# A change to a kernel

A Trainium2 kernel in raw Bass. Each change is traced through the code before it is run; then its result is given, and at the end why.

## The inputs

From the reference program:

~~~python
D_MODEL = 1024
BATCH = 1
SEQ = 1024
DEPTH = 1
D_MIX = D_MODEL
POOL_WINDOWS = (2, 4, 8, 16)
POOL_GROUPS = len(POOL_WINDOWS)
POOL_CH = 64
POOL_WIDTH = POOL_GROUPS * POOL_CH
MAX_WIN = max(POOL_WINDOWS)
HGRN_WIDTH = D_MIX - POOL_WIDTH
HGRN_HEAD_DIM = 128
HGRN_HEADS = HGRN_WIDTH // HGRN_HEAD_DIM
CHUNK = 64
D_FF = 4 * D_MODEL
RMS_EPS = 1e-5
IN_WIDTH = POOL_WIDTH + 4 * HGRN_WIDTH
GRID_W = 64
NA_HEADS = 8
NA_HEAD_DIM = 64
D_ATTN = NA_HEADS * NA_HEAD_DIM
NA_KH = 8
NA_KW = 16
Q_BLOCK_W = 16
K_BLOCK_W = 2 * NA_KW
N_COL_BLOCKS = GRID_W // Q_BLOCK_W
CONV_CH = 512
CONV_K = 31
D_FF_2 = 2816
FFN_CONV_K = 3
D_IN = 3 * D_ATTN + 2 * CONV_CH + 2 * D_MODEL
EPS = 1e-6
NEG = -1e30
_drawn_inputs = setup_inputs
def setup_inputs(seed=0):
    out = dict(first_inputs(seed))
    for name, value in second_inputs(seed + 1).items():
        if name != "x":
            out[name + "_2"] = value
    return out
def setup_inputs(seed=0):
    import zlib
    import numpy as np
    out = dict(_drawn_inputs(seed))
    spreads = {}
    factors = {'b_in_2': 7.935,
     'rpb_2': 7.892,
     'conv_dw_b_2': 8.0,
     'conv_ln_b_2': 21.567,
     'ffn_dw_b_2': 7.827,
     'conv_ln_g_2': 2.672}
    for name, (base, spread) in spreads.items():
        noise = np.random.default_rng([zlib.crc32(name.encode()), seed]).standard_normal(out[name].shape)
        drawn = base * np.exp(spread * noise) if base else spread * noise
        out[name] = __import__('jax').numpy.asarray(drawn.astype(out[name].dtype))
    for name, factor in factors.items():
        out[name] = (out[name] * factor).astype(out[name].dtype)
    return out
~~~

## The kernel

This version passes the check below. Parts that the changes do not touch are left out, as marked.

~~~python
import concourse.bass as bass
from concourse import mybir
from contextlib import ExitStack
F32 = mybir.dt.float32
F32R = mybir.dt.float32r
U32 = mybir.dt.uint32
ACT = mybir.ActivationFunctionType
ALU = mybir.AluOpType
AX = mybir.AxisListType
P = 128
SEQ = 1024
D = 1024
KT = D // P
HALF = 512
BANKS = 8
SQ_SLOTS = 4
POOL_W = 256
POOL_WINDOWS = (2, 4, 8, 16)
POOL_PAD = 16
HEADS = 6
HG_W = HEADS * P
CHUNK = 128
NC = SEQ // CHUNK
LEVELS = 7
# ... lines 25 to 28 left out
NA_HEADS = 8
DH = 64
D_ATTN = NA_HEADS * DH
KH, KW = 8, 16
WIN = KH * GRID_W
PAIRS = NA_HEADS // 2
# ... lines 35 to 37 left out
CONV_CH = 512
CT = CONV_CH // P
CONV_K = 31
# ... lines 41 to 47 left out
MLP_CHUNKS = D_FF // (2 * P)
# ... lines 49 to 51 left out
Q2, K2, V2 = 0, D_ATTN, 2 * D_ATTN
# ... lines 53 to 55 left out
VECTORS = [
# ... lines 57 to 64 left out
COL = {}
# ... lines 66 to 68 left out
        COL[_name] = _at
        _at += _n
T_POOL = 0
T_HEADS = T_POOL + POOL_W // P
T_OUT1 = T_HEADS + 4 * HEADS
T_MLP = T_OUT1 + KT
T_CB = T_MLP + 4 * MLP_CHUNKS
T_PAIRS = T_CB + CT
T_MERGE = T_PAIRS + 4 * PAIRS
# ... lines 78 to 83 stand in the diff
H_FFN = H_MIX2 + KT
SUMS_MIX1 = 0
SUMS_MLP = SUMS_MIX1 + 2 * (KT - 1)
# ... lines 87 to 90 left out
KB = 1024
A_X = BASE
A_HI = A_X + 32 * KB
A_LO = A_HI + 32 * KB
A_RAW = A_LO + 32 * KB
A_WHI = A_RAW + 8 * KB
A_WLO = A_WHI + 8 * KB
A_CONST = A_WLO + 8 * KB
A_ARENA = A_CONST + 9 * KB
A_END = 229344
def two_blocks(nc, dram, out):
    ctx = ExitStack()
    with ctx:
        def sem(name):
            return ctx.enter_context(nc.semaphore(name))
        def at(name, shape, address, dtype=F32):
# ... lines 107 to 109 left out
        h_hi = at("h_hi", [P, KT, SEQ], A_HI, F32R)
        h_lo = at("h_lo", [P, KT, SEQ], A_LO, F32R)
        w_raw = at("w_raw", [P, 2, 1024], A_RAW)
        w_hi = at("w_hi", [P, 2, 1024], A_WHI, F32R)
# ... lines 114 to 116 left out
        cols = at("cols", [P, 4 * P], A_CONST + 1024)
# ... lines 118 to 122 left out
        gain_both, gain_sq, q_bias, out_inv = (
# ... lines 124 to 126 left out
        rinv = at("rinv", [P, SEQ], A_CONST + 5 * KB)
# ... lines 128 to 137 left out
        x_in, stack_rows, rpb_pad, gain_rows = arena(
# ... lines 139 to 191 left out
        psum = ctx.enter_context(nc.psum_tensor("psum", [P, BANKS, HALF], F32))
        def banks(b, n=2):
            return psum[:, b:b + n, :].rearrange("p b t -> p (b t)")
        v_bias = cols[:, COL["b_in_2"] + V2 // P:COL["b_in_2"] + V2 // P + PAIRS]
        def col(name, k=0):
            c = COL[name] + k
            return cols[:, bass.ds(c, 1)] if not isinstance(c, int) else cols[:, c:c + 1]
# ... lines 199 to 201 left out
        weight_loaded = [sem("weight_loaded_0"), sem("weight_loaded_1")]
        weight_split = sem("weight_split")
        weight_hi = sem("weight_hi")
        tile_done = sem("tile_done")
        sp_passed, pool_passed, dve_passed = (sem(f"{e}_passed") for e in ("sp", "pool", "dve"))
# ... lines 207 to 211 left out
        rows_loaded = sem("rows_loaded")
        rows_zeroed = sem("rows_zeroed")
# ... lines 214 to 218 left out
        cols_turned = sem("cols_turned")
        cols_ready = sem("cols_ready")
# ... lines 221 to 229 left out
        mean_log = sem("mean_log")
        rinv_ready = sem("rinv_ready")
        block_rinv1 = sem("block_rinv1")
        block_mean = sem("block_mean")
# ... lines 234 to 237 left out
        x_added = sem("x_added")
# ... lines 239 to 243 left out
        pool_mixed = sem("pool_mixed")
# ... lines 245 to 283 left out
        cb_read = sem("cb_read")
# ... lines 285 to 314 left out
        att_ready = sem("att_ready")
# ... lines 316 to 340 left out
        def columns(w, first):
            v = w.rearrange("(k p) n -> p k n", p=P)
            c = slice(first, first + P) if isinstance(first, int) else bass.ds(first, P)
            return [v[:, 0:4, c], v[:, 4:8, c]]
# ... lines 345 to 362 left out
        def merge_tiles(d):
            gate_a, gate_b = gate_tiles(d + 1)
            return [gate_a, branches(d * P), gate_b]
        def ffn_up(c):
            return [columns(dram["w_up_2"], part + c * 2 * P + j * P) for j in range(2) for part in (0, D_FF2)]
        def ffn_down(c):
            return [rows(dram["w_down_2"], c * 2 * P, j * HALF) for j in range(2)]
        pool_tiles = [columns(w_in, j * P) for j in range(POOL_W // P)]
        def weight_stream(eng, step, begun=False, between=lambda n, i, j: None):
# ... lines 372 to 378 stand in the diff
                 pair_tiles(PAIRS - 1)[2:4]),
                (gate_tiles(0), KT // 2 - 1, lambda i: merge_tiles(i * 2) + merge_tiles(i * 2 + 1),
                 merge_tiles(KT - 2) + [branches((KT - 1) * P)]),
                ([], KT // 2, lambda i: [columns(dram["w_out_2"], i * 2 * P + j * P) for j in range(2)], []),
                (ffn_up(0), FFN_CHUNKS - 1, lambda i: ffn_up(i + 1) + ffn_down(i), ffn_down(FFN_CHUNKS - 1)),
            ]
            n = len(pool_tiles) if begun else 0
            for ahead, count, body, behind in parts:
# ... lines 387 to 389 left out
                if count:
                    size = len(body(0))
                    assert size % 2 == 0 and n % 2 == 0
                    with eng.Fori(0, count) as i:
                        for j, halves in enumerate(body(i)):
# ... lines 395 to 397 left out
                for j, halves in enumerate(behind):
                    step(n, n % 2, halves)
# ... lines 400 to 405 stand in the diff
                if not isinstance(n, int) or n >= 2:
                    sp.wait_ge(weight_split, n - 1)
                    sp.sem_inc(sp_passed, 1)
                for j, half in enumerate(halves):
                    dst = w_raw[:, slot, j * HALF:(j + 1) * HALF]
                    if len(half.shape) == 3:
                        dst = dst.rearrange("p (k n) -> p k n", n=P)
# ... lines 413 to 420 stand in the diff
                         dram["rpb_2"].rearrange("h r c -> (h r) c")).then_inc(rpb_loaded, 16)
            weight_stream(sp, load, begun=True)
            for t in range(KT):
                sp.wait_ge(out_ready, t + 1)
                sp.dma_start(out[0, t * P:(t + 1) * P, :], y_tok[:, t, :]).then_inc(stored, 16)
            sp.wait_ge(stored, 16 * KT)
        @block.gpsimd
        def _(pool):
            pool.memset(stack_rows[:, :, :], 0.0).then_inc(rows_zeroed, 1)
# ... lines 430 to 434 left out
            def split(n, slot, _):
                pool.wait_ge(weight_loaded[slot], arrived(n, slot))
# ... lines 437 to 448 stand in the diff
                    if k >= 2:
                        pool.wait_ge(tap_added, p * (POOL_TAPS - 1) + (k - 1))
# ... lines 451 to 464 left out
        def _(pe):
            def product(n, slot, first_bank, hi, lo, part=range(KT), split=None, halves=range(2)):
                pe.wait_ge(weight_split, n + 1)
                for k in part:
                    if split is not None:
                        pe.wait_ge(*split(k))
                    wh = w_hi[:, slot, k * P:(k + 1) * P]
                    wl = w_lo[:, slot, k * P:(k + 1) * P]
                    for j, (w, a) in enumerate(((wh, hi), (wh, lo), (wl, hi))):
                        for t in halves:
                            last = pe.matmul(psum[:, first_bank + t, :], w, a[:, k, t * HALF:(t + 1) * HALF],
                                             start=(k == 0 and j == 0), stop=(k == KT - 1 and j == 2))
                if part[-1] == KT - 1 and halves[-1] == 1:
                    last.then_inc(tile_done, 1)
            def down(n, slot, first_group, hi, lo, after_group=lambda g: None):
                pe.wait_ge(weight_split, n + 1)
                for g in range(8):
# ... lines 482 to 489 left out
                    last.then_inc(down_done if g < 7 else tile_done, 1)
# ... lines 491 to 499 left out
            def turn(src, dst_bank, tiles, done):
                for c, block_in in enumerate(tiles):
                    last = pe.transpose(psum[:, dst_bank + c // 4, (c % 4) * P:(c % 4 + 1) * P],
                                        block_in, ident[:, :])
                last.then_inc(done, 1)
# ... lines 505 to 508 left out
            def x_in_sbuf(t):
                pe.wait_ge(x_copied, t + 1)
                pe.wait_ge(x_copied_rest, t + 1)
# ... lines 512 to 515 left out
            pe.transpose(psum[:, 7, 0:KT], gain_rows[:, :], ident[0:KT, 0:KT]).then_inc(gain_turned, 1)
# ... lines 517 to 520 left out
            x_in_sbuf(0)
            pool_product(0, 0)
            for t in range(4, KT):
# ... lines 524 to 536 stand in the diff
            def project_q(h, part=range(KT)):
                pe.wait_ge(*((pool_u_ready, 2) if isinstance(h, int) and h == 0 else (zg_ready, h)))
                product(h * 4 + (T_HEADS + 1), 1, 2, h_hi, h_lo, part)
            def project_i(h, part=range(KT)):
                pe.wait_ge(zf_ready, h + 1)
                product(h * 4 + (T_HEADS + 2), 0, 0, h_hi, h_lo, part)
            def project_g(h):
                pe.wait_ge(zq_ready, h + 1)
                product(h * 4 + (T_HEADS + 3), 1, 2, h_hi, h_lo)
            first_half, second_half = range(KT // 2), range(KT // 2, KT)
# ... lines 547 to 555 stand in the diff
                    pe.wait_ge(level_merged, h * (LEVELS + 1) + (l + 2))
                meanwhile[0]()
                pe.wait_ge(o_scaled, h + 1)
                pe.wait_ge(k_ready, h + 1)
                pe.wait_ge(q_ready, h + 1)
                for c in range(NC):
                    last = pe.matmul(psum[:, 6 + c // 4, (c % 4) * P:(c % 4 + 1) * P],
# ... lines 563 to 584 left out
                pe.wait_ge(level_moved, h * LEVELS + LEVELS)
# ... lines 586 to 595 left out
                pe.wait_ge(state_ready, h * (NC - 1) + (NC - 1))
# ... lines 597 to 610 left out
            def between_steps(h):
                return [lambda: project_g(h), lambda: project_f(h + 1),
                        lambda: project_q(h + 1, first_half), lambda: project_q(h + 1, second_half),
                        lambda: project_i(h + 1, range(0, 3)), lambda: project_i(h + 1, range(3, 6)),
                        lambda: project_i(h + 1, [6]), lambda: project_i(h + 1, [7])]
            project_f(0)
            project_q(0)
            project_i(0)
            pe.wait_ge(pool_loaded, 16 * 7)
            for j in range(2):
                pe.wait_ge(pool_p_ready, j + 1)
                for t in range(2):
                    last = pe.matmul(psum[:, 4 + 2 * j + t, :], pool_w[:, j, :],
                                     pool_p[:, j, t * HALF:(t + 1) * HALF], start=True, stop=True)
                last.then_inc(pool_mixed, 1)
            pe.wait_ge(pool_ready, 2)
            with pe.Fori(0, HEADS - 1) as i:
                head(i, between_steps(i))
            def out_tile(n, slot, part):
# ... lines 630 to 638 left out
            def project_out(count, first_tile, first_added):
                with pe.Fori(0, count) as i:
                    for s in range(2):
                        pe.wait_ge(x_added, i * 2 + (first_added + s + 1))
# ... lines 643 to 654 left out
            product(T_MLP, 0, 0, h_hi, h_lo, split=normed(H_MLP))
            sum_features(sq_sum, SUMS_MLP + KT - 1, 4)
            product(T_MLP + 1, 1, 2, h_hi, h_lo)
            with pe.Fori(0, MLP_CHUNKS - 2) as i:
                mlp_up_part(i + 1, i * 4 + (T_MLP + 2))
                mlp_down_part(i, i * 4 + (T_MLP + 4))
            mlp_up_part(MLP_CHUNKS - 1, T_CB - 6)
# ... lines 662 to 674 stand in the diff
                k = slice(first * GRID_W, first * GRID_W + WIN)
                for j, (q, kk) in enumerate(((q_hi, k_hi), (q_hi, k_lo), (q_lo, k_hi))):
                    last = pe.matmul(psum[:, 4 + s % 2, :], q[:, s, :], kk[:, k], start=(j == 0), stop=(j == 2))
# ... lines 678 to 682 left out
            def weigh_values(p, s):
                first, _ = row_window(s)
                pe.wait_ge(prob_t_ready, p * ROWS + (s + 3))
                pe.wait_ge(att_ready, p * 4 + (s // 4 + 3))
                v = v_odd if first % 2 else v_even
                for c in range(4):
# ... lines 689 to 695 stand in the diff
                product(p * 4 + (T_PAIRS + 1), 1, 0, h_hi, h_lo)
                pe.wait_ge(u_read, p + 1)
# ... lines 698 to 703 stand in the diff
                    if s < ROWS:
                        scores(p, s)
                    if s == 1:
                        pe.wait_ge(k_read, p + 1)
                        pe.wait_ge(v_read, p + 1)
                        turn(v_t, 2, [v_t[:, c * P:(c + 1) * P] for c in range(8)], v_tiles_turned)
                        turn(v_t, 0, [v_t[:, c * P + GRID_W:(c + 1) * P + GRID_W] for c in range(7)], v_tiles_turned)
                    if 2 <= s < ROWS + 2:
                        turn_probabilities(p, s - 2)
                    if s == 4:
                        pe.wait_ge(v_tiles_ready, p * 2 + 2)
                    if s >= 4:
# ... lines 716 to 728 stand in the diff
                                                          (1, PAIRS + CT, branch_b, 6, conv_hi, conv_lo)):
                    pe.wait_ge(branch_split, split)
                    pe.wait_ge(read, d + 1)
                    for k in range(4):
                        at_k = slice((4 * branch + k) * P, (4 * branch + k + 1) * P)
                        wh, wl = w_hi[:, slot, at_k], w_lo[:, slot, at_k]
                        for j, (w, a) in enumerate(((wh, hi), (wh, lo), (wl, hi))):
                            for t in range(2):
                                last = pe.matmul(psum[:, bank + t, :], w, a[:, k, t * HALF:(t + 1) * HALF],
                                                 start=(k == 0 and j == 0), stop=(k == 3 and j == 2))
                last.then_inc(tile_done, 1)
            def merge_step(d, n, slot):
# ... lines 741 to 761 stand in the diff
            both_branches(KT - 1, T_OUT2 - 1, 1)
            product(T_OUT2, 0, 0, h_hi, h_lo, split=lambda k: (mix_split, KT + k + 1))
            product(T_OUT2 + 1, 1, 2, h_hi, h_lo)
# ... lines 765 to 800 left out
        def _(act):
            def square(d, first_sum, part=slice(0, SEQ)):
                if d > SQ_SLOTS:
                    act.wait_ge(sq_summed, first_sum + d - SQ_SLOTS)
                dst = sq[:, d % SQ_SLOTS, part] if d else sq_sum[:, part]
                act.activation(dst, x_t[:, d, part], ACT.Square).then_inc(sq_ready, 1)
            def inverse(m, norm, eps):
                act.wait_ge(norm_summed, norm)
                act.activation(rinv[:, :], banks(4), ACT.Ln, scale=1.0 / D, bias=eps[:, :]).then_inc(mean_log, 1)
                act.wait_ge(mean_log, m + 1)
                act.activation(rinv[:, :], rinv[:, :], ACT.Exp, scale=-0.5).then_inc(rinv_ready, 1)
            def hi_part(d, gain, part=slice(0, SEQ)):
# ... lines 813 to 835 stand in the diff
                act.wait_ge(x_turned, 2 * t + 1)
                act.activation(x_t[:, 0:4, t * P:(t + 1) * P],
                               psum[:, x_bank(t), :].rearrange("p (d t) -> p d t", t=P), ACT.Copy).then_inc(x_copied, 1)
# ... lines 839 to 844 left out
            act.activation(first_gain[:, :], psum[:, 7, 0:KT], ACT.Copy).then_inc(gain_ready, 1)
# ... lines 846 to 849 left out
            for t in range(4, KT):
                take_x(t)
# ... lines 852 to 864 stand in the diff
                half = slice(64 * (g % 2), 64 * (g % 2) + 64)
                act.dma_start(pool_w[half, g // 2, half], dram["pool_w"][g, :, :]).then_inc(pool_loaded, 16)
            act.dma_start(col_mask[:, :], dram["c_col_mask"]).then_inc(pool_loaded, 16)
            act.dma_start(pool_inv[:, :, :], dram["c_pool_inv"]).then_inc(pool_loaded, 16)
            act.dma_start(pair_mask[:, :], dram["c_pair_mask"]).then_inc(pool_loaded, 16)
# ... lines 870 to 876 left out
            for j in range(2):
                act.wait_ge(pool_mixed, j + 1)
                act.activation(mix1[:, j, :], banks(4 + 2 * j), ACT.Copy,
                               scale=col("pool_scale", j)).then_inc(pool_ready, 1)
            def mix_hi(d, mix, ready):
                act.wait_ge(*ready)
                act.activation(h_hi[:, d, :], mix[:, d, :], ACT.Copy).then_inc(mix_hi_ready, 1)
            def mix1_hi(d):
                mix_hi(d, mix1, (pool_ready, d + 1) if d < 2 else (y_ready, d))
            def head(h, last):
                def level(l):
                    if l == 0:
                        act.wait_ge(qd_start, h + 1)
                    else:
                        act.wait_ge(level_moved, h * LEVELS + l)
                    if l >= 2:
                        act.wait_ge(level_done, h * (LEVELS + 1) + l)
# ... lines 894 to 913 left out
                if last:
                    act.wait_ge(tile_done, T_OUT1)
# ... lines 916 to 920 left out
                act.activation(v_tok[:, :, :].rearrange("p c v -> p (c v)"), banks(6), ACT.Copy).then_inc(v_ready, 1)
# ... lines 922 to 932 left out
                act.activation(e_t[:, 1, :], banks(6), ACT.Square).then_inc(o_sq, 1)
                act.wait_ge(o_mean, h + 1)
                act.activation(e_t[:, 0, :], banks(4), ACT.Ln, scale=1.0 / P, bias=eps1[:, :]).then_inc(o_log, 1)
                act.wait_ge(o_log, h + 2)
                act.activation(e_t[:, 0, :], e_t[:, 0, :], ACT.Exp, scale=-0.5).then_inc(o_inv, 1)
            with act.Fori(0, HEADS - 1) as i:
                head(i, False)
            head(HEADS - 1, True)
# ... lines 941 to 946 stand in the diff
                for j in range(2):
                    act.wait_ge(act_ready, first + (j + 1))
                    act.activation(hi[:, j, :], a[:, j, :], ACT.Copy).then_inc(act_hi_ready, 1)
            def mlp_square(c):
                for j in range(2):
# ... lines 952 to 965 stand in the diff
            split_activations(mlp_a, mlp_hi, 0, None)
            with act.Fori(0, MLP_CHUNKS - 2) as i:
# ... lines 968 to 973 left out
            act.wait_ge(tile_done, T_CB - 2)
# ... lines 975 to 984 left out
            act.activation(rinv1[:, :], banks(4), ACT.Ln, scale=1.0 / D, bias=eps1[:, :]).then_inc(mean_log, 1)
            act.wait_ge(mean_log, 3)
            act.activation(rinv[:, :], rinv1[:, :], ACT.Exp, scale=-1.0)
            act.activation(rinv1[:, :], rinv1[:, :], ACT.Exp, scale=-0.5).then_inc(block_rinv1, 1)
            act.wait_ge(block_mean, 1)
            act.activation(rinv[:, :], rinv[:, :], ACT.Ln, scale=1.0 / D, bias=eps2[:, :]).then_inc(mean_log, 1)
            act.wait_ge(mean_log, 4)
            act.activation(rinv[:, :], rinv[:, :], ACT.Exp, scale=-0.5).then_inc(rinv_ready, 1)
            for c in range(CT):
                act.wait_ge(cb_read, c + 1)
# ... lines 995 to 1000 left out
            with act.Fori(0, PAIRS) as p:
# ... lines 1002 to 1028 left out
                act.activation(k_hi[:, :], qk32[:, :], ACT.Copy).then_inc(k_hi_ready, 1)
                tap_products([3])
                for s in range(ROWS + 5):
# ... lines 1032 to 1042 left out
                    if 2 <= s < ROWS + 2:
# ... lines 1044 to 1046 left out
                        act.activation(prob_t[:, u % 2, :], psum[:, 6 + u % 2, :], ACT.Copy).then_inc(prob_t_ready, 1)
                    if s in (4, 7, 10, 13):
                        tap_products([4 + (s - 4) // 3])
                    if s >= 5 and (s - 5) % 4 == 3:
# ... lines 1051 to 1059 left out
                        last.then_inc(att_ready, 1)
            act.wait_ge(att_ready, 4 + 4 * PAIRS)
            act.wait_ge(scores_done, ROWS * PAIRS)
            for c in range(PAIRS):
                act.activation(att_hi[:, c, :], att_t[:, c, :], ACT.Copy).then_inc(branch_hi, 1)
            def gate_a(d, slot):
                act.wait_ge(gate_a_read, d + 1)
                act.activation(sig_a[:, slot, :], sig_a[:, slot, :], ACT.Sigmoid, bias=col("b_in_2", d + GA2 // P))\
                   .then_inc(gate_a_ready, 1)
            def gate_b(d):
                act.wait_ge(gate_b_read, d + 1)
                act.activation(sig_b[:, :], sig_b[:, :], ACT.Sigmoid, bias=col("b_in_2", d + GB2 // P))\
                   .then_inc(gate_b_ready, 1)
# ... lines 1073 to 1083 left out
            for c in range(CT):
# ... lines 1085 to 1088 left out
                act.activation(conv_hi[:, c, :], conv_t[:, c, :], ACT.Copy).then_inc(branch_hi, 1)
# ... lines 1090 to 1095 left out
            act.wait_ge(tile_done, T_OUT2 - 1)
            for d in range(KT - 1):
                mix_hi(d, mix2, (merged, d + 2))
            act.wait_ge(tile_done, T_OUT2)
            act.dma_start(x_t[:, :, :].rearrange("p d t -> p (d t)"), x_spill).then_inc(x_back, 16)
            mix_hi(KT - 1, mix2, (merged, KT + 1))
            def ffn_middle(c):
                for j in range(2):
                    for part, buf in enumerate((ffn_gate, ffn_val)):
                        act.wait_ge(ffn_read, c * 4 + (2 + 2 * j + part + 1))
                        act.wait_ge(act_ready, c * 2 + (2 * MLP_CHUNKS + j))
                        k = c * 2 + (part * FT2 + j)
                        act.activation(buf[:, :], ffn_z[:, part, :], ACT.Identity, scale=col("ffn_dw_w_2/1", k),
                                       bias=col("ffn_dw_b_2", k)).then_inc(ffn_mid, 1)
# ... lines 1110 to 1119 left out
            act.wait_ge(tile_done, T_END - 2)
            act.dma_start(out_gain[:, :], bass.AP(dram["norm_f_g_2"].tensor, 0, [[0, P], [1, D]]))\
               .then_inc(out_gain_loaded, 16)
            def take_back(d):
                act.wait_ge(y_turned, d + 1)
                act.activation(y_tok[:, :, d * P:(d + 1) * P], banks(2 * (d % 2)).rearrange("p (t f) -> p t f", f=P),
                               ACT.Copy).then_inc(y_copied, 1)
# ... lines 1127 to 1134 left out
            act.activation(out_inv[:, :], psum[:, 4, 0:KT], ACT.Ln, scale=1.0 / D, bias=eps2[:, :]).then_inc(mean_log, 1)
            act.wait_ge(mean_log, 6)
            act.activation(out_inv[:, :], out_inv[:, :], ACT.Exp, scale=-0.5).then_inc(out_inv_ready, 1)
        @block.vector
        def _(dve):
            dve.sem_inc(down_added, 4)
            dve.sem_inc(x_added, 2)
# ... lines 1142 to 1146 left out
            dve.sem_inc(att_ready, 4)
# ... lines 1148 to 1153 left out
            def add_square(d, first_sum, first_ready, part=slice(0, SEQ)):
                dve.wait_ge(sq_ready, first_ready + d + 1)
                if d >= 2:
                    dve.wait_ge(sq_summed, first_sum + d - 1)
                dve.tensor_tensor(sq_sum[:, part], sq_sum[:, part], sq[:, d % SQ_SLOTS, part], ALU.add).then_inc(sq_summed, 1)
            def lo_part(d, gain, first, part=slice(0, SEQ)):
                dve.wait_ge(h_hi_ready, first + d + 1)
                dve.scalar_tensor_tensor(h_lo[:, d, part], x_t[:, d, part], gain, h_hi[:, d, part].bitcast(F32),
                                         ALU.mult, ALU.subtract).then_inc(h_ready, 1)
            def take_x(t):
                dve.wait_ge(x_turned, 2 * t + 2)
                bank = 2 * t + 1 if t < 4 else 5 + 2 * (t % 2)
# ... lines 1166 to 1175 left out
            for t in range(4, KT):
                take_x(t)
                if t > 4:
                    for d in range(2 * (t - 5), 2 * (t - 5) + 2):
                        if d:
                            add_square(d, SUMS_MIX1, 0, slice(0, HALF))
            for d in range(KT - 2, KT):
                add_square(d, SUMS_MIX1, 0, slice(0, HALF))
# ... lines 1184 to 1194 stand in the diff
            dve.memset(pool_a[:, 0:POOL_PAD], 0.0)
            dve.memset(pool_b[:, 0:POOL_PAD], 0.0).then_inc(pool_step, 1)
            steps = 1
            for j in range(2):
                dve.wait_ge(tile_done, T_POOL + j + 1)
                dve.tensor_tensor(pool_u[:, j, POOL_PAD:], banks(2 * j), rinv[:, :], ALU.mult).then_inc(pool_u_ready, 1)
            dve.wait_ge(pool_loaded, 16 * 7)
            for j in range(2):
                dve.wait_ge(pool_u_ready, j + 1)
                src, sums, shift = pool_u[:, j, :], [], 1
                spare = [pool_a, pool_b]
                for n in range(2 * j + 2):
# ... lines 1207 to 1212 left out
                    src, shift = dst, 2 * shift
# ... lines 1214 to 1221 left out
            def take(z, n, bank, ready):
                dve.wait_ge(tile_done, n + 1)
                dve.tensor_tensor(z[:, :], banks(bank), rinv[:, :], ALU.mult).then_inc(ready, 1)
# ... lines 1225 to 1228 left out
            def take_i(h):
                take(zv, h * 4 + (T_HEADS + 2), 0, zv_ready)
            def take_g(h):
# ... lines 1232 to 1237 stand in the diff
            steps += 1
            dve.wait_ge(pool_step, steps)
            def mix_lo(m, d, mix):
                dve.wait_ge(mix_hi_ready, KT * m + d + 1)
                dve.tensor_tensor(h_lo[:, d, :], mix[:, d, :], h_hi[:, d, :].bitcast(F32),
                                  ALU.subtract).then_inc(mix_split, 1)
            def head(h, last):
# ... lines 1245 to 1247 left out
                def move(l):
# ... lines 1249 to 1251 left out
                    dve.wait_ge(level_ready, h * LEVELS + (l + 1))
# ... lines 1253 to 1256 left out
                def merge_diagonal():
                    dve.wait_ge(level_done, h * (LEVELS + 1) + 1)
                    dve.sem_inc(dve_passed, 1)
                    mask = pair_mask[:, LEVELS * CHUNK // 2:].bitcast(U32).unsqueeze(1).to_broadcast([P, NC, CHUNK])
                    dve.copy_predicated(s_t[:, :].rearrange("p (c t) -> p c t", t=CHUNK), mask,
                                        banks(6).rearrange("p (c t) -> p c t", t=CHUNK)).then_inc(level_merged, 1)
                def merge(l, bank):
                    n, s = CHUNK >> (l + 1), 1 << l
# ... lines 1265 to 1274 stand in the diff
                        for d in tiles:
                            mix_lo(0, d, mix1)
# ... lines 1277 to 1309 left out
                dve.wait_ge(level_moved, h * LEVELS + LEVELS)
                dve.wait_ge(update_done, h + 1)
                for c in range(NC - 1):
# ... lines 1313 to 1315 left out
                    else:
                        dve.wait_ge(state_ready, h * (NC - 1) + c)
# ... lines 1318 to 1324 left out
                dve.tensor_tensor(e_t[:, 1, :], banks(6), e_t[:, 0, :], ALU.mult).then_inc(o_scaled, 1)
# ... lines 1326 to 1335 left out
            def add_out(first_tile, first_sum, first_ready, gain, first_h):
                for d in range(KT):
                    dve.wait_ge(tile_done, first_tile + d + 1)
# ... lines 1339 to 1351 stand in the diff
                for part in range(2):
                    for g in range(8):
                        if g < 7:
                            dve.wait_ge(down_done, c * 14 + (14 * first_chunk + 7 * part + g + 1))
                        else:
                            dve.wait_ge(tile_done, n + (part + 1))
                        x_d = x_t[:, 4 * part + g // 2, (g % 2) * HALF:(g % 2 + 1) * HALF]
                        dve.tensor_tensor(x_d, x_d, psum[:, 4 + g % 4, :], ALU.add).then_inc(down_added, 1)
# ... lines 1360 to 1365 left out
            def mlp_relu(c, n):
                for j in range(2):
                    dve.wait_ge(tile_done, n + (j + 1))
# ... lines 1369 to 1412 left out
            dve.tensor_tensor(rinv[:, :], rinv[:, :], banks(6), ALU.mult).then_inc(block_mean, 1)
            dve.wait_ge(rinv_ready, 3)
            dve.tensor_tensor(rinv[:, :], rinv[:, :], rinv1[:, :], ALU.mult).then_inc(rinv_ready, 1)
# ... lines 1416 to 1422 stand in the diff
                                                 ALU.mult, ALU.mult).then_inc(x_ready, 1)
            dve.wait_ge(x_ready, KT)
# ... lines 1425 to 1431 left out
            with dve.Fori(0, PAIRS) as p:
                def convolve(taps):
                    acc = conv_t[:, bass.ds(p, 1), :].rearrange("p a t -> p (a t)")
                    for tap in taps:
# ... lines 1436 to 1439 left out
                        else:
                            dve.wait_ge(conv_step, p * CONV_STEPS + tap)
# ... lines 1442 to 1444 left out
                dve.wait_ge(tile_done, p * 4 + (T_PAIRS + 1))
                dve.tensor_tensor(u, banks(2), rinv[:, :], ALU.mult).then_inc(u_read, 1)
                dve.wait_ge(u_read, p + 1)
                dve.wait_ge(cb_ready, CT)
                dve.scalar_tensor_tensor(u, u, col("b_in_2", p + CA2 // P),
                                         sig_cb[:, bass.ds(p, 1), :].rearrange("p a t -> p (a t)"),
                                         ALU.add, ALU.mult).then_inc(u_ready, 1)
                dve.wait_ge(u_ready, p + 1)
                convolve(range(0, 5))
                dve.wait_ge(tile_done, p * 4 + (T_PAIRS + 2))
                dve.tensor_tensor(qk32[:, :], banks(0), rinv[:, :], ALU.mult).then_inc(q_read, 1)
# ... lines 1456 to 1468 left out
                dve.wait_ge(tile_done, p * 4 + (T_PAIRS + 3))
                dve.tensor_tensor(qk32[:, :], banks(2), rinv[:, :], ALU.mult).then_inc(k_read, 1)
# ... lines 1471 to 1474 left out
                dve.wait_ge(tile_done, p * 4 + (T_PAIRS + 4))
                dve.tensor_tensor(v_t[:, :], banks(0), rinv[:, :], ALU.mult).then_inc(v_read, 1)
# ... lines 1477 to 1506 left out
            def gate_a(d, n, slot):
                dve.wait_ge(tile_done, n + 1)
                dve.wait_ge(merged, d if not isinstance(d, int) or d >= 1 else 1)
                dve.tensor_tensor(sig_a[:, slot, :], banks(2), rinv[:, :], ALU.mult).then_inc(gate_a_read, 1)
            def gate_b(d, n):
                dve.wait_ge(tile_done, n + 1)
                dve.wait_ge(merged, d + 1)
                dve.tensor_tensor(sig_b[:, :], banks(0), rinv[:, :], ALU.mult).then_inc(gate_b_read, 1)
# ... lines 1515 to 1537 left out
            def merge_step(d, n, slot):
                gate_a(d + 1, n, 1 - slot)
                merge(d, n + 1, slot)
                gate_b(d + 1, n + 2)
# ... lines 1542 to 1558 left out
            def ffn_steps(c, j):
                def tap(part, buf, left):
# ... lines 1561 to 1629 left out
def kernel(**inputs):
# ... lines 1631 to 1634 left out
    arrays, dram = {}, {}
    given = {name: np.ascontiguousarray(inputs[name]) for name in _INS} | _constants()
    for name, a in given.items():
# ... lines 1638 to 1640 left out
        dram[name] = nc.dram_tensor(f"in_{name}", a.shape, mybir.dt.from_np(a.dtype), kind="ExternalInput").ap()
# ... lines 1642 to 1644 left out
~~~

## The check

Each version is built for the chip and then run in the instruction-level simulator with its race detector on. The run must end, and the outputs must be finite and agree with the reference within bounds. A version can fail by a data race, a semaphore race, a deadlock, NaN or inf, wrong values, a read of memory that it has not written, or a refusal by the build. The simulator fills memory that was never written with NaN and refuses most reads of bytes that still belong to an earlier tile.

## Change 1, to the kernel above

~~~diff
--- before.py
+++ after.py
@@ -78,6 +78,7 @@
 T_OUT2 = T_MERGE + 3 * KT
 T_FFN = T_OUT2 + KT
 T_END = T_FFN + 6 * FFN_CHUNKS
+SPLIT_BY_ACT = (T_OUT1 + 2, T_OUT1 + 3)
 H_MIX1 = 0
 H_MLP = H_MIX1 + 2 * KT
 H_MIX2 = H_MLP + KT
@@ -372,7 +373,8 @@
             parts = [
                 ([] if begun else pool_tiles, 0, None, []),
                 (head_tiles(0), HEADS - 1, lambda i: head_tiles(i + 1), []),
-                ([], KT // 2, lambda i: [columns(dram["w_out"], i * 2 * P + j * P) for j in range(2)], []),
+                ([columns(dram["w_out"], j * P) for j in range(4)], KT // 2 - 2,
+                 lambda i: [columns(dram["w_out"], (i + 2) * 2 * P + j * P) for j in range(2)], []),
                 (mlp_up(0), MLP_CHUNKS - 1, lambda i: mlp_up(i + 1) + mlp_down(i), mlp_down(MLP_CHUNKS - 1)),
                 ([], CT // 2, lambda i: [columns(w_in2, CB2 + i * 2 * P + j * P) for j in range(2)], []),
                 (pair_tiles(0)[0:2], PAIRS - 1, lambda p: pair_tiles(p)[2:4] + pair_tiles(p + 1)[0:2],
@@ -400,6 +402,8 @@
                     between(n - count * size - j, count, j)
                     n += 1
             assert n == T_END
+        def arrived(n, slot):
+            return (n - slot) * 16 + 32
         @block.sync
         def _(sp):
             def load(n, slot, halves):
@@ -413,8 +417,25 @@
                     sp.dma_start(dst, half).then_inc(weight_loaded[slot], 16)
             for t in range(KT):
                 sp.dma_start(x_in[:, t, :], dram["x"][0, t * P:(t + 1) * P, :]).then_inc(x_loaded[t], 16)
-                if t in (1, 5):
-                    load(t // 4, t // 4, pool_tiles[t // 4])
+                if t in (0, 5):
+                    load(t // 5, t // 5, pool_tiles[t // 5])
+            sp.wait_ge(rows_zeroed, 1)
+            for s, stack in enumerate(VECTORS):
+                r = 0
+                for name, n in stack:
+                    if "/" in name:
+                        name, tap = name.split("/")
+                        src = dram[name][int(tap), :].rearrange("(n c) -> n c", c=P)
+                    elif name == "conv_dw_w_2":
+                        src = dram[name].rearrange("k (n c) -> n k c", c=P)
+                    else:
+                        src = dram[name].rearrange("(n c) -> n c", c=P)
+                    if len(src.shape) == 3:
+                        for t in range(CT):
+                            sp.dma_start(stack_rows[t * CONV_K:(t + 1) * CONV_K, s, :], src[t]).then_inc(rows_loaded, 16)
+                    else:
+                        sp.dma_start(stack_rows[r:r + n, s, :], src).then_inc(rows_loaded, 16)
+                    r += n
             sp.wait_ge(rpb_zeroed, 1)
             left = GRID_W - KW
             sp.dma_start(rpb_pad[0:NA_HEADS * RPB_H, left:left + RPB_W],
@@ -437,12 +458,11 @@
                 if not isinstance(n, int) or n >= 2:
                     pool.wait_ge(tile_done, n - 1)
                 pool.sem_inc(pool_passed, 1)
-                pool.tensor_copy(w_hi[:, slot, :], w_raw[:, slot, :]).then_inc(weight_hi, 1)
+                if not isinstance(n, int) or n not in SPLIT_BY_ACT:
+                    pool.tensor_copy(w_hi[:, slot, :], w_raw[:, slot, :]).then_inc(weight_hi, 1)
                 pool.wait_ge(weight_hi, n + 1)
                 pool.tensor_tensor(w_lo[:, slot, :], w_raw[:, slot, :], w_hi[:, slot, :].bitcast(F32),
                                    ALU.subtract).then_inc(weight_split, 1)
-            def arrived(n, slot):
-                return (n - slot) * 16 + 32
             def add_taps(p, taps):
                 for k in taps:
                     pool.wait_ge(tap_ready, p * POOL_TAPS + (k + 1))
@@ -524,13 +544,13 @@
                 x_in_sbuf(t - 2)
                 turn_x(t, 4 + 2 * (t % 2))
             pool_product(1, 0)
-            pe.wait_ge(rows_loaded, 16 * (sum(len(stack) for stack in VECTORS) + CT - 1))
-            x_in_sbuf(KT - 1)
-            turn(stack_rows, 7, [stack_rows[:, s, :] for s in range(4)], cols_turned)
             pool_product(0, 1)
             pe.wait_ge(memsets, 4)
             sum_features(sq_sum, SUMS_MIX1 + 2 * (KT - 1), 4)
             pool_product(1, 1)
+            pe.wait_ge(rows_loaded, 16 * (sum(len(stack) for stack in VECTORS) + CT - 1))
+            x_in_sbuf(KT - 1)
+            turn(stack_rows, 7, [stack_rows[:, s, :] for s in range(4)], cols_turned)
             def project_f(h):
                 pe.wait_ge(*((pool_u_ready, 1) if isinstance(h, int) and h == 0 else (zv_ready, h)))
                 product(h * 4 + T_HEADS, 0, 0, h_hi, h_lo)
@@ -547,9 +567,10 @@
             def head(h, meanwhile):
                 def level(l, bank):
                     pe.wait_ge(level_ready, h * LEVELS + (l + 1))
+                    keys = CHUNK if l < LEVELS - 1 else CHUNK // 2
                     for c in range(NC):
                         e = e_t[:, l % 2, c * CHUNK:(c + 1) * CHUNK]
-                        last = pe.matmul(psum[:, bank, c * (CHUNK // 2):(c + 1) * (CHUNK // 2)], e,
+                        last = pe.matmul(psum[0:keys, bank, c * (CHUNK // 2):(c + 1) * (CHUNK // 2)], e[:, 0:keys],
                                          level_parts(e, l)[:, :, 1, :], start=True, stop=True)
                     last.then_inc(level_done, 1)
                 def merged_up_to(l):
@@ -662,13 +683,14 @@
             mlp_down_part(MLP_CHUNKS - 2, T_CB - 4)
             mlp_down_part(MLP_CHUNKS - 1, T_CB - 2, mlp_hi_last, mlp_lo_last)
             product(T_CB, 0, 0, h_hi, h_lo, split=normed(H_MIX2))
+            product(T_CB + 1, 1, 2, h_hi, h_lo, range(KT // 2))
             sum_features(sq_sum, SUMS_MIX2 + KT + 3, 4)
-            product(T_CB + 1, 1, 2, h_hi, h_lo, range(KT // 2))
+            product(T_CB + 1, 1, 2, h_hi, h_lo, range(KT // 2, KT))
             sum_features(sq_sum_gain, SUMS_MIX2 + 2 * KT - 1, 6)
-            product(T_CB + 1, 1, 2, h_hi, h_lo, range(KT // 2, KT))
-            for c in range(2, CT):
-                pe.wait_ge(cb_read, c - 1)
-                product(T_CB + c, c % 2, 2 * (c % 2), h_hi, h_lo)
+            pe.wait_ge(mean_log, 3)
+            product(T_CB + 2, 0, 4, h_hi, h_lo)
+            pe.wait_ge(block_mean, 1)
+            product(T_CB + 3, 1, 6, h_hi, h_lo)
             def scores(p, s):
                 first, _ = row_window(s)
                 pe.wait_ge(scores_max, p * ROWS + (s + 1))
@@ -689,7 +711,7 @@
                     last = pe.matmul(psum[:, (s // 4) % 2, (s % 4) * P:(s % 4 + 1) * P], v[:, first // 2 + c, :],
                                      prob_t[:, s % 2, c * P:(c + 1) * P], start=(c == 0), stop=(c == 3))
                 last.then_inc(prob_t_used, 1)
-            pe.wait_ge(cb_read, CT)
+            pe.wait_ge(cb_read, 2)
             product(T_PAIRS, 0, 2, h_hi, h_lo)
             with pe.Fori(0, PAIRS) as p:
                 pe.wait_ge(att_ready, p * 4 + 4)
@@ -698,6 +720,7 @@
                 product(p * 4 + (T_PAIRS + 2), 0, 2, h_hi, h_lo)
                 pe.wait_ge(q_read, p + 1)
                 product(p * 4 + (T_PAIRS + 3), 1, 0, h_hi, h_lo)
+                pe.wait_ge(cb_read, CT)
                 pe.wait_ge(q_split, p + 1)
                 pe.wait_ge(k_split, p + 1)
                 for s in range(ROWS + 4):
@@ -716,13 +739,13 @@
                         weigh_values(p, s - 4)
                     if s >= ROWS:
                         product(p * 4 + (T_PAIRS + 4), 0, 2, h_hi, h_lo, range(2 * (s - ROWS), 2 * (s - ROWS) + 2))
-            def gate_a(d, n, slot):
+            def gate_a(d, n, slot, part=range(KT)):
                 pe.wait_ge(gate_a_read, d)
-                product(n, slot, 2, h_hi, h_lo)
-            def gate_b(d, n, slot):
+                product(n, slot, 2, h_hi, h_lo, part)
+            def gate_b(d, n, slot, part=range(KT)):
                 if not isinstance(d, int) or d >= 1:
                     pe.wait_ge(gate_b_read, d)
-                product(n, slot, 0, h_hi, h_lo)
+                product(n, slot, 0, h_hi, h_lo, part)
             def both_branches(d, n, slot):
                 pe.wait_ge(weight_split, n + 1)
                 for branch, split, read, bank, hi, lo in ((0, PAIRS, branch_a, 4, att_hi, att_lo),
@@ -741,21 +764,27 @@
                 gate_a(d + 1, n, slot)
                 both_branches(d, n + 1, 1 - slot)
                 gate_b(d + 1, n + 2, slot)
+            pe.wait_ge(att_ready, 4 + 4 * PAIRS)
+            gate_b(0, T_MERGE + 1, 1, first_half)
             pe.wait_ge(conv_step, CONV_STEPS * CT)
             for t in range(2):
                 for c in range(CT):
                     last = pe.matmul(psum[:, 4 + t, :], ones[:, :], conv_t[:, c, t * HALF:(t + 1) * HALF],
                                      start=(c == 0), stop=(c == CT - 1))
             last.then_inc(ln_summed, 1)
-            pe.wait_ge(att_ready, 4 + 4 * PAIRS)
-            gate_b(0, T_MERGE + 1, 1)
+            gate_b(0, T_MERGE + 1, 1, second_half)
+            gate_a(1, T_MERGE + 2, 0, first_half)
             pe.wait_ge(ln_sq_ready, CT)
             for t in range(2):
                 for c in range(CT):
                     last = pe.matmul(psum[:, 6 + t, :], ones[:, :], ln_sq[:, c, t * HALF:(t + 1) * HALF],
                                      start=(c == 0), stop=(c == CT - 1))
             last.then_inc(ln_var, 1)
-            with pe.Fori(0, KT // 2 - 1) as i:
+            gate_a(1, T_MERGE + 2, 0, second_half)
+            both_branches(0, T_MERGE + 3, 1)
+            gate_b(1, T_MERGE + 4, 0)
+            merge_step(1, T_MERGE + 5, 1)
+            with pe.Fori(1, KT // 2 - 1) as i:
                 for s in range(2):
                     merge_step(i * 2 + s, i * 6 + (T_MERGE + 2 + 3 * s), s)
             merge_step(KT - 2, T_OUT2 - 4, 0)
@@ -813,23 +842,6 @@
                 act.activation(h_hi[:, d, part], x_t[:, d, part], ACT.Copy, scale=gain).then_inc(h_hi_ready, 1)
             act.dma_start(ident[:, :], dram["c_ident"]).then_inc(consts_loaded, 16)
             act.dma_start(gain_rows[:, :], dram["norm_mix_g"].rearrange("(k p) -> k p", p=P)).then_inc(gain_loaded, 16)
-            act.wait_ge(rows_zeroed, 1)
-            for s, stack in enumerate(VECTORS):
-                r = 0
-                for name, n in stack:
-                    if "/" in name:
-                        name, tap = name.split("/")
-                        src = dram[name][int(tap), :].rearrange("(n c) -> n c", c=P)
-                    elif name == "conv_dw_w_2":
-                        src = dram[name].rearrange("k (n c) -> n k c", c=P)
-                    else:
-                        src = dram[name].rearrange("(n c) -> n c", c=P)
-                    if len(src.shape) == 3:
-                        for t in range(CT):
-                            act.dma_start(stack_rows[t * CONV_K:(t + 1) * CONV_K, s, :], src[t]).then_inc(rows_loaded, 16)
-                    else:
-                        act.dma_start(stack_rows[r:r + n, s, :], src).then_inc(rows_loaded, 16)
-                    r += n
             def x_bank(t):
                 return 2 * t if t < 4 else 4 + 2 * (t % 2)
             def take_x(t):
@@ -852,13 +864,13 @@
                 for d in range(2 * (t - 4), 2 * (t - 4) + 2):
                     square(d, SUMS_MIX1, slice(0, HALF))
             split_x(1)
-            act.wait_ge(cols_turned, 1)
-            act.activation(cols[:, :], psum[:, 7, :], ACT.Copy).then_inc(cols_ready, 1)
             for d in range(KT):
                 square(d, SUMS_MIX1 + KT - 1, slice(HALF, SEQ))
             act.wait_ge(rpb_loaded, 16)
             act.dma_start(rpb_spill, rpb_pad[0:NA_HEADS * RPB_H, :]).then_inc(rpb_stored, 16)
             inverse(0, 1, eps1)
+            act.wait_ge(cols_turned, 1)
+            act.activation(cols[:, :], psum[:, 7, :], ACT.Copy).then_inc(cols_ready, 1)
             act.wait_ge(rpb_stored, 16)
             act.wait_ge(pool_w_zeroed, 1)
             for g in range(4):
@@ -941,6 +953,10 @@
             mix1_hi(KT - 1)
             act.wait_ge(mix_split, KT)
             act.dma_start(x_t[:, KT - 1, :], x_spill[:, (KT - 1) * SEQ:]).then_inc(x_back_last, 16)
+            for n in SPLIT_BY_ACT:
+                act.wait_ge(weight_loaded[n % 2], arrived(n, n % 2))
+                act.wait_ge(tile_done, n - 1)
+                act.activation(w_hi[:, n % 2, :], w_raw[:, n % 2, :], ACT.Copy).then_inc(weight_hi, 1)
             def split_activations(a, hi, first, after):
                 if after is not None:
                     act.wait_ge(tile_done, after)
@@ -952,14 +968,15 @@
                     act.wait_ge(up_read, c * 2 + (2 + j + 1))
                     act.activation(mlp_a[:, j, :], mlp_a[:, j, :], ACT.Square).then_inc(act_ready, 1)
             def next_norm(m, norm, first_added, first_sum, last_use, gain, eps):
+                for d in range(KT - 1):
+                    act.wait_ge(x_added, first_added + d + 1)
+                    square(d, first_sum)
+                act.wait_ge(tile_done, last_use)
                 for d in range(KT):
                     if d == KT - 1:
-                        act.wait_ge(tile_done, last_use)
-                        hi_part(0, col(gain, 0))
-                    act.wait_ge(x_added, first_added + d + 1)
-                    square(d, first_sum)
-                for d in range(1, KT):
+                        act.wait_ge(x_added, first_added + KT)
                     hi_part(d, col(gain, d))
+                square(KT - 1, first_sum)
                 inverse(m, norm, eps)
             next_norm(1, 2, 2, SUMS_MLP, T_MLP, "norm_mlp_g", eps1)
             mlp_square(0)
@@ -1184,11 +1201,6 @@
             split_x(1)
             for d in range(1, KT):
                 add_square(d, SUMS_MIX1 + KT - 1, KT, slice(HALF, SEQ))
-            dve.wait_ge(cols_ready, 1)
-            both, g1, b = COL["final_norm_g"], COL["norm1_g_2"], COL["b_in_2"] + Q2 // P
-            dve.tensor_tensor(gain_both[:, :], cols[:, both:both + KT], cols[:, g1:g1 + KT], ALU.mult)
-            dve.tensor_tensor(gain_sq[:, :], cols[:, both:both + KT], cols[:, both:both + KT], ALU.mult)
-            dve.tensor_scalar(q_bias[:, 0:PAIRS], cols[:, b:b + PAIRS], DH ** -0.5, None, ALU.mult)
             dve.wait_ge(rinv_ready, 1)
             dve.memset(pool_w[:, :, :], 0.0).then_inc(pool_w_zeroed, 1)
             dve.memset(pool_u[:, :, 0:POOL_PAD], 0.0)
@@ -1232,6 +1244,11 @@
                 take(zg, h * 4 + (T_HEADS + 3), 2, zg_ready)
             for take_z in (take_f, take_q, take_i):
                 take_z(0)
+            dve.wait_ge(cols_ready, 1)
+            both, g1, b = COL["final_norm_g"], COL["norm1_g_2"], COL["b_in_2"] + Q2 // P
+            dve.tensor_tensor(gain_both[:, :], cols[:, both:both + KT], cols[:, g1:g1 + KT], ALU.mult)
+            dve.tensor_tensor(gain_sq[:, :], cols[:, both:both + KT], cols[:, both:both + KT], ALU.mult)
+            dve.tensor_scalar(q_bias[:, 0:PAIRS], cols[:, b:b + PAIRS], DH ** -0.5, None, ALU.mult)
             dve.wait_ge(x_spilled, 16)
             dve.wait_ge(pool_ready, 2)
             dve.memset(s_t[:, :], 0.0).then_inc(pool_step, 1)
@@ -1265,10 +1282,11 @@
                     dve.wait_ge(level_merged, h * (LEVELS + 1) + (l + 1))
                     dve.wait_ge(level_done, h * (LEVELS + 1) + (l + 2))
                     dve.sem_inc(dve_passed, 1)
-                    mask = pair_mask[:, l * CHUNK // 2:(l + 1) * CHUNK // 2].bitcast(U32)\
-                        .rearrange("p (n s) -> p n s", s=s).unsqueeze(1).to_broadcast([P, NC, n, s])
-                    right = s_t[:, :].rearrange("p (c n two s) -> p c n two s", c=NC, two=2, s=s)[:, :, :, 1, :]
-                    dve.copy_predicated(right, mask, psum[:, bank, :].rearrange("p (c n s) -> p c n s", c=NC, s=s))\
+                    keys = CHUNK if l < LEVELS - 1 else CHUNK // 2
+                    mask = pair_mask[0:keys, l * CHUNK // 2:(l + 1) * CHUNK // 2].bitcast(U32)\
+                        .rearrange("p (n s) -> p n s", s=s).unsqueeze(1).to_broadcast([keys, NC, n, s])
+                    right = s_t[0:keys, :].rearrange("p (c n two s) -> p c n two s", c=NC, two=2, s=s)[:, :, :, 1, :]
+                    dve.copy_predicated(right, mask, psum[0:keys, bank, :].rearrange("p (c n s) -> p c n s", c=NC, s=s))\
                        .then_inc(level_merged, 1)
                 def begin_mix(*tiles):
                     if last:
@@ -1339,13 +1357,12 @@
                     if d == KT - 1:
                         dve.wait_ge(x_back_last, 16)
                     dve.tensor_tensor(x_t[:, d, :], x_t[:, d, :], banks(2 * (d % 2)), ALU.add).then_inc(x_added, 1)
-                    if d == KT - 1:
-                        lo_part(0, col(gain, 0), first_h)
-                    if d >= 2:
+                    if 2 <= d < KT - 1:
                         add_square(d - 1, first_sum, first_ready)
-                add_square(KT - 1, first_sum, first_ready)
-                for d in range(1, KT):
+                for d in range(KT):
                     lo_part(d, col(gain, d), first_h)
+                for d in range(KT - 2, KT):
+                    add_square(d, first_sum, first_ready)
             dve.wait_ge(x_back, 16)
             add_out(T_OUT1, SUMS_MLP, 2 * KT, "norm_mlp_g", H_MLP)
             def add_down(c, n, first_chunk, after_group=lambda g: None):
@@ -1416,7 +1433,7 @@
             dve.wait_ge(rinv_ready, 4)
             for c in range(CT):
                 dve.wait_ge(tile_done, T_CB + c + 1)
-                dve.tensor_tensor(sig_cb[:, c, :], banks(2 * (c % 2)), rinv[:, :], ALU.mult).then_inc(cb_read, 1)
+                dve.tensor_tensor(sig_cb[:, c, :], banks(2 * c), rinv[:, :], ALU.mult).then_inc(cb_read, 1)
                 if c == 1:
                     for d in range(KT):
                         dve.scalar_tensor_tensor(x_t[:, d, :], x_t[:, d, :], col("final_norm_g", d), rinv1[:, :],
~~~

### Trace

1. The hunks, in diff order.
 - `SPLIT_BY_ACT` is T_OUT1+2 and T_OUT1+3.
 - The `w_out` stream is peeled to four tiles ahead and two trips.
 - `arrived` moves outward.
 - SP takes the `VECTORS` loads from ACT, and the first weight load moves to t=0.
 - Pool skips the `w_hi` copy for two tiles, and ACT makes it (`weight_hi`).
 - PE turns `stack_rows` into bank 7 after `pool_product(1, 1)`.
 - The last level uses 64 keys.
 - T_CB+2 and T_CB+3 go to banks 4 and 6, with new waits on `mean_log`, `block_mean` and `cb_read`.
 - The gate products are split into halves around the layer-norm sums, and the first two merge steps are peeled.
 - ACT copies `cols` after `inverse(0, ...)`, and the DVE's `cols_ready` wait moves after `take_i(0)`.
 - `next_norm` and `add_out` are reordered.

2. Weight stream. T_OUT1 = 2+24 = 26. Four peeled tiles are n=26..29, then two trips of size 2 give 30..33, with `(i + 2) * 2 * P` giving columns 4P, 5P, 6P, 7P. The total is still eight, and n=30 is even, so the asserts and `n == T_END` hold. Tiles 28 and 29 are Python ints, so the Pool test `n not in SPLIT_BY_ACT` is decided at build.

3. ACT split. For n=28 ACT waits `weight_loaded[0] >= 28*16+32` and `tile_done >= 27`. Tile 26 was the last user of slot 0, so `w_hi` is free; SP's load of tile 30 waits `weight_split >= 29`, after Pool's subtract. For n=29 it waits `tile_done >= 28`. Copy with an F32R output is already used for `h_hi`.

4. Can ACT's increment for 28 meet Pool's wait `weight_hi >= 28` for tile 27? ACT needs tile 26 complete. Pool's copy of 27 is ordered before that only if PE began tile 27 before finishing 26. `out_tile(n, slot, part)` takes a part, which suggests tiles 26 and 27 are interleaved during the last head, but its calls are left out. Not decided. For 28 against 29, both increments are ACT's, in queue order, and 29 additionally needs tile 27 complete. Pool's copy of 30 follows its own `weight_hi >= 30` wait.

5. SP loads. `load(0, 0)` at t=0 and `load(1, 1)` at t=5 have n<2, so no wait. SP waits `rows_zeroed` from Pool's first memset. The number of `rows_loaded` increments is unchanged. ACT's removed block carried only that `rows_zeroed` wait, which SP now holds.

6. Bank use around the late turn. `sum_features(..., 4)` now precedes `x_in_sbuf(KT - 1)`. Could it overwrite x tile 6 in banks 4 and 5? The sum follows the second-half squares, which read the copied x, so it comes after both take_x streams, given the left-out waits in `split_x`. Bank 7 is turned into only after `x_in_sbuf(7)`.

7. The cols copy. Before, DVE waited `cols_ready` ahead of all pool work, so PE's `pool_p_ready` also covered bank 7 and `cols`. Now the pool product j=1 writes banks 6 and 7 after `pool_p_ready` and `pool_loaded` >= 112. The seven `pool_loaded` DMAs are issued by ACT after the cols copy, and also after `rpb_stored` and `pool_w_zeroed`. The Trainium skill's PSUM page says the sequencer waits only for dispatch of earlier engine work, so this chain is weaker than a semaphore. ACT's `scale=col("pool_scale", j)` also reads `cols`; the seven lines between those DMAs and that read are left out. This remains the weakest place: the bank 7 order rests on ACT's queue and the DMA round trip, and a `cols_ready` wait on ACT cannot be seen.

8. `stack_rows` lifetime. DVE's memsets after `rinv_ready` 1 may now precede the turn. Whether `pool_w` or `pool_u` overlaps `stack_rows` depends on the arena lines left out. No overlap is shown.

9. Level 6. `keys`=64, s=64, n=1. The matmul writes psum[0:64] from `e[:, 0:64]`; the DVE mask, target and source all use 0:64. Keys 64..127 lie in the right half themselves, so this pairing takes none of them. Levels 0..5 keep 128. Legal and equal.

10. CB tiles. T_CB+1 halves keep banks 2 and 3. ACT's third Ln reads banks 4 and 5 and gives `mean_log` 3 (inverses gave 1 and 2), so T_CB+2 into banks 4 and 5 is covered. DVE's `block_mean` follows its read of banks 6 and 7, covering T_CB+3. DVE reads `banks(2 * c)`: 0, 2, 4, 6, matching. T_PAIRS writes banks 2 and 3 after `cb_read` 2, T_PAIRS+1 writes 0 and 1, and scores on bank 4 wait `cb_read` CT.

11. Merge. The pair loop's last tail product is tile T_MERGE, slot 0. Then come +1 (gate_b 0, slot 1), +2 (gate_a 1, slot 0), +3 branches, +4 gate_b 1; `merge_step(1, T_MERGE+5, 1)`; and i=1 starts at T_MERGE+8. Each half pair gives one `tile_done`. `att_ready` is awaited before bank 0 is written. `gate_a(1)` waits `gate_a_read` 1 ahead of `ln_var`: a deadlock only if DVE reads gate 0 after the variance, and those lines are left out.

12. Norm. ACT squares 0..6; DVE adds squares 1..5 at d=2..6. Square 5 needs `sq_summed` first_sum+1, and square 6 needs +2; both are met. Then `hi_part` 0..7 run after `tile_done` and `x_added` KT, `lo_part` 0..7 follow, ACT makes square 7 (needs +3), and DVE adds 6 and 7. The order of increments matches and no cycle forms.

13. Weighing. Every printed count, slot and bank agrees. The riskiest new access is the pool product into bank 7 after the later cols copy, held by ACT's program order ahead of the `pool_loaded` DMAs; the interleaving for `weight_hi` comes next. No fault is certain on the printed lines, so a pass is narrowly the better forecast, with a data race the main alternative.

Verdict before the run: it passes the check (chance of passing: 56 in 100).

### Result

The version failed with a data race.

~~~text
PsumBankConflict: PSUM bank conflict (core 0): PE WRITE(psum) and the earlier Activation READ(psum) both use PSUM bank 7, partitions 0-31, and nothing orders them: the earlier instruction is Activation instruction #47 and engine PE is only synchronized with Activation instructions through #46.
Prior Instruction I-6564 : ACT Activation wait:S[cols_turned]>=1 out=[dt.float32@cols_58_set:[[512, 128], [1, 512]]] in=[dt.float32@psum_set+3584:[[4096, 128], [1, 512]], 0, 1, 0] func=ActivationFunctionType.Copy  update:S[cols_ready]++1
Current Instruction I-1897 :  PE Matmult out=[dt.float32@psum_set+3584:[[4096, 128], [1, 512]]] in=[dt.float32@pool_p_103_set+1536:[[2048, 128], [1, 512]], dt.float32@pool_w_97_set+128:[[256, 128], [1, 128]]] start_tensor_calc=True stop_tensor_calc=True tile_size=(128, 128) tile_position=(0, 0)  update:S[pool_mixed]++1
~~~

## Trying a fix

Step 7 named this place: Activation #47 is its later `cols` copy of bank 7, and the PE matmul is its pool product j=1, synchronized only through #46. PE needs `cols_ready` before that loop; `pool_mixed` then also covers ACT's `pool_scale` read.

~~~diff
--- before.py
+++ after.py
@@ -638,4 +638,5 @@
             project_q(0)
             project_i(0)
+            pe.wait_ge(cols_ready, 1)
             pe.wait_ge(pool_loaded, 16 * 7)
             for j in range(2):
~~~

The copy increments `cols_ready` on completion, so the product into bank 7 now follows the read. The copy needs only `cols_turned`, which PE gives earlier, so the new wait closes no cycle and changes no count. The remaining risk is a fault hidden so far: step 4's `weight_hi` interleaving, or step 11's wait on `gate_a_read` ahead of `ln_var`; both rest on left-out lines. A pass is the likelier outcome. Chance of passing: 70 in 100.

The patched version passed the check.

The run confirms that a wait on `cols_ready` ends the reported conflict; the patched version was not run on a chip. The patch cures the fault; it also orders the j = 0 product, which writes banks 4 and 5, after the copy. "The copy needs only `cols_turned`" is false: in ACT's queue it also stands behind the `rpb_loaded` wait and `inverse(0, 1, eps1)`. The new wait still closes no cycle, because PE's wait on `pool_loaded` already needs ACT to pass those points. The pass does not test the other hunks alone.

## Why change 1 failed

Two engines on one PSUM bank and quadrant need a semaphore, and sequencer work waits only for the dispatch of earlier work. The rule comes from the message and the Trainium skill's PSUM page. Before the change, DVE waited `cols_ready` ahead of the pool sums, so `pool_u_ready`, on which PE waits in `project_f(0)` and `project_q(0)`, carried that order to PE.

On a chip an overlap would be an error and wrong data. Three projections follow the turn in PE's program before this write, so an actual overlap may be improbable; harm is unclear, not run.

The trace in hindsight. Step 7 reached the place and then left it open. It called the remaining chain merely the weakest place, and step 13 said "No fault is certain on the printed lines".

The assumption was that ACT's program order ahead of the `pool_loaded` DMAs might count as an order. The page cited in step 7 already denies that. PE's waits between the turn and the j = 1 product are `pool_loaded`, `pool_p_ready` and the earlier projections' waits; none of them is on `cols_ready`.

Step 7 was right that no `cols_ready` wait on ACT can be seen. The lines from the copy to the seven DMAs are all printed and hold none, so `pool_loaded` carries no order from the copy to PE. The doubt raised in step 4 about `weight_hi` is not what failed: the patched version keeps those lines and passes. Step 12 is wrong on one point, which plays no part in the failure: only `hi_part` 7 waits for `first_added + KT`, while `hi_part` 0 to 6 need `tile_done` and the smaller `x_added` counts already awaited for the squares.

To carry over. When a wait moves later on one engine, list every engine that received its order through a following semaphore, and check each later access by them to the memory that the wait protected; in PSUM, any access to the same bank and quadrant counts. A DMA issued afterwards by the reader's queue, with neither a drain nor a wait that covers the read before it, does not show that the read has completed.
